# A change to a kernel

A Trainium2 kernel in raw Bass. Each change is traced through the code before it is run; then its result is given, and at the end why.

## The inputs

From the reference program:

~~~python
D_MODEL = 2048
BATCH = 1
SEQ = 256
DEPTH = 2
N_MIXERS = 2
NORM_EPS = 1e-6
ATT_HEADS = 16
ATT_HEAD_DIM = D_MODEL // ATT_HEADS
ATT_WIDTH = ATT_HEADS * ATT_HEAD_DIM
MOBA_BLOCK = 256
MOBA_TOPK = 3
MOBA_QCHUNK = 16
ROPE_THETA = 10000.0
MLSTM_HEADS = 8
MLSTM_V_WIDTH = 2 * D_MODEL
MLSTM_V_DIM = MLSTM_V_WIDTH // MLSTM_HEADS
MLSTM_QK_DIM = MLSTM_V_DIM // 2
MLSTM_QK_WIDTH = MLSTM_HEADS * MLSTM_QK_DIM
MLSTM_CONV = 4
MLSTM_CHUNK = 64
MLSTM_IN_WIDTH = 2 * MLSTM_QK_WIDTH + 3 * MLSTM_V_WIDTH + 2 * MLSTM_HEADS
kernel_name = "hybrid_moba_mlstm_adaln"
_drawn_inputs = setup_inputs
def setup_inputs(seed: int = 0) -> dict:
    key = jax.random.key(seed)
    ks = jax.random.split(key, 16)
    d = D_MODEL
    n_att = (DEPTH + 1) // 2
    n_ml = DEPTH // 2
    nrm = jax.random.normal
    x = nrm(ks[0], (BATCH, SEQ, d), jnp.float32)
    c = nrm(ks[1], (BATCH, d), jnp.float32)
    norm_w = 1.0 + 0.02 * nrm(ks[2], (DEPTH, d), jnp.float32)
    ada_w = nrm(ks[3], (DEPTH, d, 3 * d), jnp.float32) * d ** -0.5
    ada_b = 0.02 * nrm(ks[4], (DEPTH, 3 * d), jnp.float32)
    att_w_in = nrm(ks[5], (n_att, d, 4 * ATT_WIDTH), jnp.float32) * d ** -0.5
    att_q_norm = 1.0 + 0.02 * nrm(ks[6], (n_att, ATT_HEAD_DIM), jnp.float32)
    att_k_norm = 1.0 + 0.02 * nrm(ks[7], (n_att, ATT_HEAD_DIM), jnp.float32)
    att_w_out = nrm(ks[8], (n_att, ATT_WIDTH, d), jnp.float32) * ATT_WIDTH ** -0.5
    mlstm_w_in = nrm(ks[9], (n_ml, d, MLSTM_IN_WIDTH), jnp.float32) * d ** -0.5
    i_bias = 0.1 * nrm(ks[10], (n_ml, MLSTM_HEADS), jnp.float32)
    f_bias = 3.0 + 3.0 * jax.random.uniform(ks[11], (n_ml, MLSTM_HEADS), jnp.float32)
    mlstm_gate_b = jnp.concatenate([i_bias, f_bias], axis=-1)
    mlstm_conv_w = nrm(ks[12], (n_ml, MLSTM_CONV, 2 * MLSTM_QK_WIDTH), jnp.float32) * MLSTM_CONV ** -0.5
    mlstm_norm_w = 1.0 + 0.02 * nrm(ks[13], (n_ml, MLSTM_V_WIDTH), jnp.float32)
    mlstm_w_out = nrm(ks[14], (n_ml, MLSTM_V_WIDTH, d), jnp.float32) * MLSTM_V_WIDTH ** -0.5
    return {"x": x, "c": c, "norm_w": norm_w, "ada_w": ada_w, "ada_b": ada_b,
            "att_w_in": att_w_in, "att_q_norm": att_q_norm, "att_k_norm": att_k_norm,
            "att_w_out": att_w_out, "mlstm_w_in": mlstm_w_in, "mlstm_gate_b": mlstm_gate_b,
            "mlstm_conv_w": mlstm_conv_w, "mlstm_norm_w": mlstm_norm_w, "mlstm_w_out": mlstm_w_out}
def setup_inputs(seed=0):
    import zlib
    import numpy as np
    out = dict(_drawn_inputs(seed))
    spreads = {}
    factors = {'norm_w': 6.063, 'att_q_norm': 8.0, 'att_k_norm': 8.0, 'mlstm_norm_w': 8.0}
    for name, (base, spread) in spreads.items():
        noise = np.random.default_rng([zlib.crc32(name.encode()), seed]).standard_normal(out[name].shape)
        drawn = base * np.exp(spread * noise) if base else spread * noise
        out[name] = __import__('jax').numpy.asarray(drawn.astype(out[name].dtype))
    for name, factor in factors.items():
        out[name] = (out[name] * factor).astype(out[name].dtype)
    return out
~~~

## The kernel

This version passes the check below. Parts that the changes do not touch are left out, as marked.

~~~python
from contextlib import ExitStack
import concourse.bass as bass
from concourse import mybir
ALU = mybir.AluOpType
ACT = mybir.ActivationFunctionType
AX = mybir.AxisListType
F32 = mybir.dt.float32
F32R = mybir.dt.float32r
BF16 = mybir.dt.bfloat16
P = 128
D = 2048
SEQ = 256
NT = SEQ // P
KT = D // P
EPS = 1e-6
H0, HD = 16, 128
G0 = 4
HG = H0 // G0
H1, DK, DV = 8, 256, 512
QK1 = H1 * DK
VW1 = H1 * DV
TAPS = 4
# ... lines 23 to 25 left out
NC = 512
KG = 2
UNIT = KT // KG
BODY = 5 * UNIT
HEAD = 4 * UNIT
LEAD = 5
ADA_SLOTS = 4
# ... lines 33 to 56 left out
NG0 = len(ORDER0)
IN0 = 12
# ... lines 59 to 63 left out
C_ID, C_TRI, C_MASK, C_COS, C_SIN = 0, P, 3 * P, 4 * P, 4 * P + NT * HD
C_ALL = 4 * P + 2 * NT * HD
def build(nc, x, c, norm_w, ada_w, ada_b, att_w_in, att_q_norm, att_k_norm, att_w_out,
# ... lines 67 to 69 left out
    w_in1 = mlstm_w_in[0].rearrange("(t p) n -> p t n", p=P)
# ... lines 71 to 76 left out
    with ctx:
        def sb(name, shape, dt=F32):
            return ctx.enter_context(nc.sbuf_tensor(name, shape, dt))
        raw = sb("raw", [P, LEAD, KG * NC])
        w_hi = sb("w_hi", [P, LEAD, KG * NC], F32R)
        w_lo = sb("w_lo", [P, LEAD, KG * NC], F32R)
        h_hi = sb("h_hi", [P, KT, SEQ], F32R)
        h_lo = sb("h_lo", [P, KT, SEQ], F32R)
# ... lines 85 to 140 left out
        xnT = stream[:].rearrange("p t n -> p (t n)").rearrange("p (k s) -> p k s", s=SEQ)
        cv = part(0, 1024, "p (j t) -> p j t", j=4)
        v1 = part(1024, 1024, "p (t n) -> p t n", t=NT)
        o1 = part(2048, 1024, "p (t n) -> p t n", t=NT)
        z1 = part(3072, 1024, "p (t n) -> p t n", t=NT)
        y1 = part(4096, 1024, "p (t n) -> p t n", t=NT)
        decay = part(5120, 384)
# ... lines 148 to 153 stand in the diff
        e_row = work[0:H1, 2560:2816]
        log_f = work[0:H1, 2816:3072]
        cum_f = work[0:H1, 3072:3328]
        a_row = work[0:H1, 3328:3584]
        m_row = work[0:H1, 3584:3840]
        m_tot = work[0:H1, 3840:4096]
        ident = const[:, C_ID:C_ID + P]
        tri = const[:, C_TRI:C_TRI + SEQ]
# ... lines 162 to 186 left out
        both = [ctx.enter_context(nc.psum_tensor(f"proj{a}", [P, NT, NC], F32)) for a in range(2)]
        mixes = [ctx.enter_context(nc.psum_tensor(f"mix{a}", [P, 2, NC], F32)) for a in range(2)]
        proj = [[both[a][:, t, :] for t in range(NT)] for a in range(2)]
        mix = [mixes[i // 2][:, i % 2, :] for i in range(4)]
        def sem(name):
            return ctx.enter_context(nc.semaphore(name))
        consts_in, rows_in, norms_in, gates_in = (sem(n) for n in (
            "consts_in", "rows_in", "norms_in", "gates_in"))
        x_in, x_again, ones_set, rows_turned = (sem(n) for n in (
            "x_in", "x_again", "ones_set", "rows_turned"))
        cond_ready, rows_out, masks_ready, rope_table = (sem(n) for n in (
            "cond_ready", "rows_out", "masks_ready", "rope_table"))
        pad_zeroed, half_set, hi_ready, lo_ready = (sem(n) for n in (
            "pad_zeroed", "half_set", "hi_ready", "lo_ready"))
        granule_used, ada_tile, ada_bias_in, ada_summed = (sem(n) for n in (
            "granule_used", "ada_tile", "ada_bias_in", "ada_summed"))
        gate_out, mod_out, bias_zeroed, in_evac = (sem(n) for n in (
            "gate_out", "mod_out", "bias_zeroed", "in_evac"))
        out_part, out_evac, xsq_ready, xss_ready = (sem(n) for n in (
            "out_part", "out_evac", "xsq_ready", "xss_ready"))
        xrs_step, xn_act, xn_dve, ht_done = (sem(n) for n in (
            "xrs_step", "xn_act", "xn_dve", "ht_done"))
        h_act, h_ready, rope_part, rope_done = (sem(n) for n in (
            "h_act", "h_ready", "rope_part", "rope_done"))
        qk_rs_step, qkt_done, qkT_ready, s0_done = (sem(n) for n in (
            "qk_rs_step", "qkt_done", "qkT_ready", "s0_done"))
        max_step, p0_ready, inv0_ready, pt0_done = (sem(n) for n in (
            "max_step", "p0_ready", "inv0_ready", "pt0_done"))
        pT0_ready, pv0_done, y_done, yt_done = (sem(n) for n in (
            "pT0_ready", "pv0_done", "y_done", "yt_done"))
        y_hi_ready, y_lo_ready, gate_hi_ready, gate_lo_ready = (sem(n) for n in (
            "y_hi_ready", "y_lo_ready", "gate_hi_ready", "gate_lo_ready"))
        gates_done, g_step, g_act, gate_zeroed = (sem(n) for n in (
            "gates_done", "g_step", "g_act", "gate_zeroed"))
        row_step, a_stored, a_in, bc_masked = (sem(n) for n in (
            "row_step", "a_stored", "a_in", "bc_masked"))
        m_done, mask_step = (sem(n) for n in ("m_done", "mask_step"))
        neg_m_ready, floor_ready, conv_step, qk1_ready = (sem(n) for n in (
            "neg_m_ready", "floor_ready", "conv_step", "qk1_ready"))
        s1_done, d1_ready, p1_ready, den_step = (sem(n) for n in (
            "s1_done", "d1_ready", "p1_ready", "den_step"))
        pt1_done, pT1_ready, pv1_done, sq1_ready = (sem(n) for n in (
            "pt1_done", "pT1_ready", "pv1_done", "sq1_ready"))
        coef_step, y_part, x1_step, x1_chunk = (sem(n) for n in (
            "coef_step", "y_part", "x1_step", "x1_chunk"))
        stored, stream_zeroed, gate_summed = (sem(n) for n in (
# ... lines 233 to 238 stand in the diff
        ada_in = [ctx.enter_context(nc.semaphore(f"ada_in{i}")) for i in range(ADA_SLOTS)]
        def wait(eng, sem, value):
            if not isinstance(value, int) or value > 0:
# ... lines 242 to 249 stand in the diff
        ADA_GATE1 = ADA_GATE0 + 2 * KT
        SUM_AFTER = {10: 1, 21: 2, 36: 3}
        SUM_MOD1 = {70: 4, 86: 5, 96: 6, 110: 7}
        Z_COPIES = ((0, 3), (1, 6), (2, 9), (3, 13))
# ... lines 254 to 257 left out
        def takes0():
            at = {}
            spans = ((-LEAD, 14, KT), (9, 2, 5), (11, 10, 11), (21, 2, 5), (23, 13, 11), (40, 105, 6 * KT))
# ... lines 261 to 276 left out
        def pair0(u, g, r):
            if u == O_:
                a = r // 2 + (g == 0)
            elif g == 0 and u < V_:
                a = u
            elif g == 0 and u == V_:
                return mixes[0]
            elif in_parts(u, g):
                if r < 6 and not (g == 1 and u == Z_ and r >= 4) or (u, g) == (Z_, 0):
                    return mixes[1]
                a = (u, g) == (Z_, 2)
# ... lines 288 to 296 stand in the diff
            if u == O_:
                load_out(sp, w_out0, g, 0, c, r)
            else:
                load_raw(sp, 0, c, w_in0[:, KG * r:KG * r + KG, u * D + g * NC:u * D + (g + 1) * NC])
# ... lines 301 to 308 stand in the diff
            t0 = KG * (q % 2)
            load_raw(sp, it, c, w[:, bass.ds(g * 4 + t0, KG), (q // 2) * NC:(q // 2 + 1) * NC])
        def load_ada(sp, n):
            if n < ADA_GATE0:
# ... lines 313 to 315 left out
            cols = [slice(0, 2), slice(b * NC, (b + 1) * NC)] if kind == MOD else \
                [slice(2, 3), slice(b * 2 * NC, (b + 1) * 2 * NC)]
            if n % KT == 0:
                wait(sp, ada_tile, n - KT + 1)
                bias = ada_bias[0:1] if kind == MOD else ada_bias[0:1].rearrange("p s n -> p (s n)")
                sp.dma_start(bias, ada_rows[layer:layer + 1, cols[0], cols[1]]).then_inc(ada_bias_in, 16)
            wait(sp, ada_tile, n - ADA_SLOTS + 1)
            dst = ada_raw[:, n % ADA_SLOTS]
            if kind == GATE:
                dst = dst.rearrange("p s n -> p (s n)")
            sp.dma_start(dst, ada[layer][:, n % KT, cols[0], cols[1]]).then_inc(ada_in[n % ADA_SLOTS], 16)
        def sp_group1(sp, it, at={}):
            for i in range(BODY):
                if i < HEAD:
# ... lines 330 to 334 left out
        def sp_program(sp):
# ... lines 336 to 349 left out
            for i in range(-LEAD, NG0 - LEAD):
# ... lines 351 to 353 left out
                if i == START:
# ... lines 355 to 358 left out
                    sp.dma_start(gate_w[:], w_in1[:, :, 2 * QK1 + 3 * VW1:]).then_inc(gates_in, 16)
# ... lines 360 to 372 left out
            base = NG0 + HEAD + (H1 - 1) * BODY
            for q in range(UNIT):
                load_out(sp, w_out1, H1 - 1, 0, base + q, q)
            for q in range(CHUNKS):
                sp.wait_ge(out_evac, 2 + CHUNKS * (G0 + H1 - 1) + q + 1)
# ... lines 378 to 380 left out
        def hi(act, it, c):
            act.wait_ge(raw_in[c % LEAD], fills(it, c) * 16)
            wait(act, granule_used, number(it, c) - LEAD + 1)
            act.activation(w_hi[:, c % LEAD, :], raw[:, c % LEAD, :], ACT.Copy).then_inc(hi_ready, 1)
        def norm_act(act, layer):
# ... lines 386 to 394 left out
            for q in range(CHUNKS):
# ... lines 396 to 398 left out
                act.activation(xn[:, 0, q * NC:(q + 1) * NC], stream[:, 0, q * NC:(q + 1) * NC],
                               ACT.Copy, scale=xrs[:, 0:1]).then_inc(xn_act, 1)
# ... lines 401 to 414 left out
        def h_make(act, layer, q):
            act.wait_ge(mod_out, q // 2 + 1 if layer == 0 else 2 * CHUNKS)
            if layer:
                act.wait_ge(ht_done, UNIT + q + 1)
# ... lines 419 to 422 left out
            wait(act, h_ready, UNIT * layer + q - 1)
            for k in range(2):
                kt = 2 * q + k
                src = turn_bank(layer, q)[:, k * SEQ:(k + 1) * SEQ] if layer else xnT[:, kt, :]
                act.activation(h_hi[:, kt, :], src, ACT.Identity, scale=scale_c[:, layer, kt:kt + 1],
                               bias=shift_c[:, layer, kt:kt + 1])
                act.activation(h_full[:, q % 2, k * SEQ:(k + 1) * SEQ], src, ACT.Identity,
                               scale=scale_c[:, layer, kt:kt + 1],
                               bias=shift_c[:, layer, kt:kt + 1]).then_inc(h_act, 1)
        def z_copy(act, j, c):
            act.wait_ge(granule_used, c + 1)
            act.activation(parts[j], mixes[1][:], ACT.Copy).then_inc(z_copied, 1)
# ... lines 435 to 438 left out
        def q_evac(act, g, c):
            wait(act, s0_done, g)
            qk_evac(act, g, 0, c)
        def qk_evac(act, g, u, c):
            act.wait_ge(granule_used, c + 1)
            ps = pair0(u, g, UNIT - 1)
            act.activation(qk_in[:, u].rearrange("p t h d -> p t (h d)"), ps[:], ACT.Copy)
            wait(act, in_evac, in0(g, u) - 1)
# ... lines 447 to 451 left out
            op.then_inc(in_evac, 1)
        def vz_evac(act, g, u, c, dst, func=ACT.Copy):
            act.wait_ge(granule_used, c + 1)
            act.activation(dst, pair0(u, g, UNIT - 1)[:], func).then_inc(in_evac, 1)
        def copy_evac(act, u, end, dst, func=ACT.Copy):
            act.wait_ge(granule_used, end)
            act.activation(dst, both[u % 2][:], func).then_inc(in_evac, 1)
# ... lines 459 to 463 left out
        def exp0(act, g):
            act.wait_ge(max_step, 2 * g + 2)
            for h in range(HG):
                for t in range(NT):
                    a, b = (0, P) if t == 0 else (P, 3 * P)
                    i = t * HG + h
                    op = act.activation(p0[:, h, a:b], mix[h][:, a:b], ACT.Exp, scale=q_scale[:, i:i + 1],
                                        bias=neg_max[:, i:i + 1], accum_out=row_sum[:, i:i + 1])
            op.then_inc(p0_ready, 1)
        def pT0_evac(act, g):
            act.wait_ge(pt0_done, g + 1)
            for i in range(2):
                op = act.activation(pT0[:, 2 * i:2 * i + 2, :], mixes[i][:, :, 0:3 * P], ACT.Copy)
            op.then_inc(pT0_ready, 1)
        def y_hi_act(act, n, scales=None, y_hi=y_hi[:]):
            act.wait_ge(yt_done, n + 1)
            if scales is None:
                op = act.activation(y_hi.rearrange("p (a f) s -> p a (f s)", a=2), mixes[1][:], ACT.Copy)
            else:
                for f in range(4):
                    op = act.activation(y_hi[:, f, :], mix[2 + f // 2][:, (f % 2) * SEQ:(f % 2 + 1) * SEQ], ACT.Copy,
                                        scale=vnorm_c[:, bass.ds(scales * 4 + f, 1)])
            op.then_inc(y_hi_ready, 1)
        def gate_evac(act, bank, b):
# ... lines 488 to 497 stand in the diff
                           ).then_inc(qk1_ready, 1)
        def decay1(act, h):
            if isinstance(h, int) and h == 0:
                act.wait_ge(neg_m_ready, 1)
                act.wait_ge(bc_masked, 1)
            for t in range(NT):
                a, b = (0, P) if t == 0 else (P, 3 * P)
                op = act.activation(decay[:, a:b], a_bc_flat[:, bass.ds(h * 384 + a, b - a)], ACT.Exp,
                                    bias=neg_m_flat[:, bass.ds(h + t * H1, 1)])
            op.then_inc(d1_ready, 1)
        def pT1_evac(act, h):
            act.wait_ge(pt1_done, h + 1)
            act.activation(pT1, mix[1][:, 0:3 * P], ACT.Copy).then_inc(pT1_ready, 1)
        def squares1(act, h):
            act.wait_ge(pv1_done, h + 1)
            for t in range(NT):
                op = act.activation(y1[:, t, :], mix[2 + t][:], ACT.Square, accum_out=ss1[:, t:t + 1])
            op.then_inc(sq1_ready, 1)
# ... lines 516 to 527 stand in the diff
            for i in range(start, n):
                prepare(eng, it, base + i + LEAD)
                for task in tasks.get(i, []):
                    task()
        def merged(*tables):
            out = {}
            for t in tables:
                for i, tasks in t.items():
                    out.setdefault(i, []).extend(tasks)
            return out
        def gate_tasks(fn, places, b0):
            return {p: [lambda j=j, bank=bank: fn(bank, b0 + j)] for j, (p, bank) in enumerate(places)}
        def act_program(act):
            act.wait_ge(consts_in, 16)
            act.activation(mask_b[:], const[:, C_MASK:C_MASK + P], ACT.Copy)
            act.activation(ident_b[:], ident, ACT.Copy).then_inc(masks_ready, 1)
            act.wait_ge(rows_turned, 1)
            act.activation(cond[:], proj[1][0][:, 0:KT], ACT.Silu).then_inc(cond_ready, 1)
# ... lines 546 to 548 left out
            layer0 = merged(
# ... lines 550 to 557 left out
                *[{GROUP0[g] + 7: [lambda g=g: q_evac(act, g, GROUP0[g] + 7)],
# ... lines 559 to 562 left out
                   GROUP0[g] + 27: [lambda g=g: pT0_evac(act, g)]} for g in range(1, G0)],
                {GROUP0[1] + 34: [lambda: y_hi_act(act, 1)], GROUP0[2] + 34: [lambda: y_hi_act(act, 2)],
                 GROUP0[3] + 31: [lambda: vz_evac(act, 3, Z_, GROUP0[3] + 31, z0[3], ACT.Silu)],
                 GROUP0[3] + 34: [lambda: y_hi_act(act, 3, None, y_hi_last)]},
                gate_tasks(lambda bank, b: gate_evac(act, bank, b), SUM_GATE0, 0))
            run(act, hi, 0, 0, NG0, layer0, -LEAD)
            norm_act(act, 1)
# ... lines 570 to 577 stand in the diff
                {1: [lambda: y_hi_act(act, G0, 0)]}, act_group1(act, 1, 0, NG0 + HEAD),
                gate_tasks(lambda bank, b: gate_evac(act, bank, b), SUM_GATE1, CHUNKS + 2)))
            with act.Fori(1, H1 - 2) as it:
                run(act, hi, it, NG0 + HEAD, BODY, merged(
                    {1: [lambda: y_hi_act(act, it + G0, it)]}, act_group1(act, it + 1, it, NG0 + HEAD)))
            it = H1 - 2
            run(act, hi, it, NG0 + HEAD, BODY, merged(
                {1: [lambda: y_hi_act(act, it + G0, it)],
                 34: [lambda: y_hi_act(act, G0 + H1 - 1, H1 - 1, y_hi_last)]},
                act_group1(act, H1 - 1, it, NG0 + HEAD)))
            run(act, hi, 0, NG0 + HEAD + (H1 - 1) * BODY, UNIT - LEAD, {})
        def lo(dve, it, c):
            dve.wait_ge(hi_ready, number(it, c) + 1)
            dve.tensor_tensor(w_lo[:, c % LEAD, :], raw[:, c % LEAD, :], w_hi[:, c % LEAD, :].bitcast(F32),
                              ALU.subtract).then_inc(lo_ready, 1)
        def take_ada(dve, n):
# ... lines 594 to 599 left out
            else:
                if n >= ADA_GATE1:
                    dve.wait_ge(gate_summed, 2 * ((n - ADA_GATE1) // KT + 1))
                else:
                    wait(dve, ada_summed, n // KT - 1)
# ... lines 605 to 618 left out
        def z_add(dve, j, c, sem_, value):
            dve.wait_ge(granule_used, c + 1)
# ... lines 621 to 633 left out
        def h_rest(dve, layer, q):
            dve.wait_ge(h_act, KT * layer + 2 * (q + 1))
            dve.tensor_tensor(h_lo[:, 2 * q:2 * q + 2, :].rearrange("p k t -> p (k t)"), h_full[:, q % 2, :],
                              h_hi[:, 2 * q:2 * q + 2, :].rearrange("p k t -> p (k t)").bitcast(F32),
                              ALU.subtract).then_inc(h_ready, 1)
        def rope_tables(dve):
            dve.wait_ge(norms_in, 48)
            half = HD // 2
# ... lines 642 to 648 left out
        def rope(dve, g, u):
            half = HD // 2
            dve.wait_ge(in_evac, in0(g, u))
            wait(dve, rope_done, 2 * g + u)
            if u == 0:
                wait(dve, pv0_done, g)
            src, dst = qk_in[:, u], rot[:, u]
# ... lines 656 to 687 left out
        def y0_out(dve, g):
            dve.wait_ge(pv0_done, g + 1)
            dve.wait_ge(inv0_ready, g + 1)
            if g == G0 - 1:
                dve.wait_ge(in_evac, IN0)
# ... lines 693 to 702 left out
        def y_lo_dve(dve, n, scales=None, y_hi=y_hi[:], y_lo=y_lo[:]):
# ... lines 704 to 708 left out
            else:
                for f in range(4):
                    src = mix[2 + f // 2][:, (f % 2) * SEQ:(f % 2 + 1) * SEQ]
                    op = dve.scalar_tensor_tensor(out=y_lo[:, f, :], in0=src, scalar=vnorm_c[:, bass.ds(scales * 4 + f, 1)],
                                                  in1=y_hi[:, f, :].bitcast(F32), op0=ALU.mult, op1=ALU.subtract)
            op.then_inc(y_lo_ready, 1)
        def gate_both(q):
            return gate[:, q * NC:(q + 1) * NC].rearrange("p (o n) -> p o n", o=1).to_broadcast([P, NT, NC])
        def out_evac0(dve, o, q, c):
            dve.wait_ge(granule_used, c + 1)
# ... lines 719 to 721 left out
        def out_evac1(dve, o, q, end):
            dve.wait_ge(granule_used, end)
            dve.wait_ge(out_evac, o * CHUNKS + (q + 2))
            dve.tensor_tensor(scaled, both[q % 2][:], gate_both(q), ALU.mult).then_inc(out_part, 1)
            dve.wait_ge(out_part, (o - G0) * CHUNKS + (q + 1))
            x_q = stream[:, :, q * NC:(q + 1) * NC]
            dve.tensor_tensor(x_q, scaled, x_q, ALU.add).then_inc(out_evac, 1)
        def layer0_end(dve, q):
            dve.wait_ge(out_evac, 2 + CHUNKS * (G0 - 1) + q + 1)
            x_q = stream[:, :, q * NC:(q + 1) * NC]
            dve.tensor_tensor(x_q, x_q, gate_both(q), ALU.mult).then_inc(x1_step, 1)
            dve.wait_ge(x1_step, q + 1)
# ... lines 734 to 740 stand in the diff
                if tap == 0:
                    op = dve.tensor_scalar(cv[:, j, :], src, w, None, ALU.mult)
                else:
                    dve.wait_ge(conv_step, h * 16 + (4 * tap + j - 3))
                    op = dve.scalar_tensor_tensor(out=cv[:, j, :], in0=src, scalar=w, in1=cv[:, j, :],
                                                  op0=ALU.mult, op1=ALU.add)
                op.then_inc(conv_step, 1)
        def p1_out(dve, h):
            dve.wait_ge(s1_done, h + 1)
            dve.wait_ge(d1_ready, h + 1)
            for t in range(NT):
                a, b = (0, P) if t == 0 else (P, 3 * P)
                op = dve.scalar_tensor_tensor(out=p1[:, a:b], in0=mix[0][:, a:b], scalar=SCALE1, in1=decay[:, a:b],
                                              op0=ALU.mult, op1=ALU.mult, accum_out=den1[:, t:t + 1])
            op.then_inc(p1_ready, 1)
            dve.wait_ge(p1_ready, h + 1)
            dve.scalar_tensor_tensor(out=inv1, in0=den1, scalar=-1.0, in1=den1, op0=ALU.mult, op1=ALU.max
                                     ).then_inc(den_step, 1)
            dve.wait_ge(den_step, 3 * h + 1)
            if isinstance(h, int) and h == 0:
                dve.wait_ge(floor_ready, 1)
            f = floor_flat[:, :, bass.ds(h, 1)]
            iv = inv1.rearrange("p (t o) -> p t o", o=1)
            dve.tensor_tensor(iv, iv, f, ALU.max).then_inc(den_step, 1)
            dve.wait_ge(den_step, 3 * h + 2)
            dve.reciprocal(inv1, inv1).then_inc(den_step, 1)
        def y1_part(dve, h):
            dve.wait_ge(coef_step, 6 * h + 6)
            dve.wait_ge(in_evac, 4 * h + (IN0 + 3))
            for t in range(NT):
                op = dve.scalar_tensor_tensor(out=y1[:, t, :], in0=mix[2 + t][:], scalar=coef1[:, t:t + 1],
                                              in1=o1[:, t, :], op0=ALU.mult, op1=ALU.mult)
            op.then_inc(y_part, 1)
        def y1_out(dve, h):
            dve.wait_ge(y_part, h + 1)
            dve.wait_ge(in_evac, 4 * h + (IN0 + 4))
            for t in range(NT):
                op = dve.tensor_tensor(y1[:, t, :], y1[:, t, :], z1[:, t, :], ALU.mult)
            op.then_inc(y_done, 1)
# ... lines 780 to 798 left out
        def gates_evac(act):
            act.wait_ge(gates_done, 1)
            act.activation(f_row, mix[0][F_ROW:F_ROW + H1, 0:SEQ], ACT.Identity, bias=gate_b[F_ROW:F_ROW + H1, :])
            act.activation(i_row, mix[0][0:H1, 0:SEQ], ACT.Identity, bias=gate_b[0:H1, :]).then_inc(g_act, 1)
        def gates_log(act):
            act.wait_ge(g_step, 1)
            act.activation(e_row, e_row, ACT.Exp).then_inc(g_act, 1)
            act.wait_ge(g_act, 2)
            act.activation(e_row, e_row, ACT.Ln, bias=ones[0:H1, 0:1]).then_inc(g_act, 1)
        def a_store(act):
            act.wait_ge(row_step, 3)
            act.dma_start(a_dram, a_row).then_inc(a_stored, 16)
        def a_spread(act):
            act.wait_ge(a_stored, 16)
            act.dma_start(a_bc[:, :, P:3 * P], a_dram.rearrange("(o h) n -> o h n", o=1).to_broadcast([P, H1, SEQ])
                          ).then_inc(a_in, 16)
        def floor_exp(act):
            act.wait_ge(m_done, 1)
            act.activation(neg_m_flat, mix[2][:, 0:16], ACT.Copy, scale=-1.0).then_inc(neg_m_ready, 1)
            act.activation(floor_m[:].rearrange("p t h -> p (t h)"), mix[2][:, 16:32], ACT.Exp, scale=-1.0
                           ).then_inc(floor_ready, 1)
        def gates_a(dve):
            dve.wait_ge(g_act, 1)
            dve.scalar_tensor_tensor(out=e_row, in0=f_row, scalar=-1.0, in1=f_row, op0=ALU.mult, op1=ALU.min
                                     ).then_inc(g_step, 1)
        def gates_rows(dve):
            dve.wait_ge(g_act, 3)
            dve.scalar_tensor_tensor(out=log_f, in0=f_row, scalar=0.0, in1=e_row, op0=ALU.min, op1=ALU.subtract
                                     ).then_inc(row_step, 1)
            dve.wait_ge(row_step, 1)
            dve.tensor_tensor_scan(out=cum_f, data0=log_f, data1=log_f, initial=0.0, op0=ALU.add, op1=ALU.min
                                   ).then_inc(row_step, 1)
            dve.wait_ge(row_step, 2)
            dve.tensor_tensor(a_row, i_row, cum_f, ALU.subtract).then_inc(row_step, 1)
            dve.wait_ge(row_step, 3)
            dve.tensor_tensor_scan(out=m_row, data0=a_row, data1=a_row, initial=0.0, op0=ALU.max, op1=ALU.max
                                   ).then_inc(row_step, 1)
            dve.wait_ge(row_step, 4)
            dve.tensor_tensor(m_tot, cum_f, m_row, ALU.add).then_inc(row_step, 1)
        def bc_mask(dve):
            dve.wait_ge(a_in, 16)
            below = const[:, C_MASK:C_MASK + P].rearrange("p (o n) -> p o n", o=1).to_broadcast([P, H1, P])
# ... lines 841 to 848 stand in the diff
            dve.wait_ge(cond_ready, 1)
            for n in range(KT):
                take_ada(dve, n)
                if n == 1:
                    dve.wait_ge(conv_turned, 1)
                    dve.tensor_copy(vnorm_c[:], proj[0][1][:, 128:160])
                    dve.tensor_copy(conv_flat, proj[0][1][:, 0:P]).then_inc(rows_out, 1)
# ... lines 856 to 862 left out
                if n == 9:
                    for q in range(4, UNIT):
                        xnT_copy(dve, q)
            outs = [GROUP0[g + 1] - UNIT for g in (1, 2)] + [LAST0 - UNIT]
            layer0 = merged(
# ... lines 868 to 874 left out
                *[{GROUP0[g] + 8: [lambda g=g: rope(dve, g, 0)], GROUP0[g] + 16: [lambda g=g: rope(dve, g, 1)],
                   GROUP0[g] + 22: [lambda g=g: max0(dve, g)], GROUP0[g] + 25: [lambda g=g: inv0(dve, g)],
                   GROUP0[g] + 32: [lambda g=g: y0_out(dve, g)]} for g in range(1, G0)],
# ... lines 878 to 884 left out
                {LAST0 + 2 * q + 1: [lambda q=q: out_evac0(dve, G0 - 1, q, LAST0 + 2 * q + 1),
                                     lambda q=q: layer0_end(dve, q)] for q in range(CHUNKS)})
            run(dve, lo, 0, 0, NG0, layer0, -LEAD)
            norm_sum(dve, 1)
            norm_scale(dve, 1)
            for q in range(4, UNIT):
# ... lines 891 to 897 stand in the diff
                return {HEAD + 2 * q + 1: [lambda q=q: out_evac1(dve, it + G0, q, number(it, NG0 + HEAD + HEAD + 2 * q + 2))]
                        for q in range(CHUNKS)}
            run(dve, lo, 0, NG0 + HEAD, BODY, merged(
                {1: [lambda: y_lo_dve(dve, G0, 0)], HEAD: [lambda: dve.wait_ge(gate_out, 2 * CHUNKS)]},
                dve_group1(dve, 1, 32), evacs1(0),
                {i: [lambda a=a: take_ada(dve, ADA_GATE1 + KT + a) for a in g] for i, g in AT_GATE1.items()}))
            with dve.Fori(1, H1 - 2) as it:
                run(dve, lo, it, NG0 + HEAD, BODY, merged(
                    {1: [lambda: y_lo_dve(dve, it + G0, it)]}, dve_group1(dve, it + 1, 32), evacs1(it)))
            it = H1 - 2
            run(dve, lo, it, NG0 + HEAD, BODY, merged(
                {1: [lambda: y_lo_dve(dve, it + G0, it)],
                 34: [lambda: y_lo_dve(dve, G0 + H1 - 1, H1 - 1, y_hi_last, y_lo_last)]},
                dve_group1(dve, it + 1, 32), evacs1(it)))
            base = NG0 + HEAD + (H1 - 1) * BODY
            for i in range(UNIT):
                if i < UNIT - LEAD:
                    lo(dve, 0, base + i + LEAD)
                if i % 2:
                    out_evac1(dve, G0 + H1 - 1, i // 2, base + i + 1)
        def gpsimd_program(pool):
# ... lines 919 to 938 left out
            for g in range(G0):
                pool.wait_ge(in_evac, in0(g, 1))
# ... lines 941 to 946 left out
            pool.memset(qk_pad[:, :, 0:TAPS - 1], 0.0).then_inc(pad_zeroed, 1)
# ... lines 948 to 960 left out
        def three(pe, out_, a_hi, a_lo, b_hi, b_lo, start, stop, **kw):
            pe.matmul(out_, a_hi, b_hi, start=start, stop=False, **kw)
            pe.matmul(out_, a_hi, b_lo, start=False, stop=False, **kw)
            return pe.matmul(out_, a_lo, b_hi, start=False, stop=stop, **kw)
        def unit_wait(pe, n, u, o):
            wait(pe, in_evac, n - 1)
            if u < 2:
                pe.wait_ge(out_evac, o * CHUNKS + (1 + u))
        def granule0(pe, c):
            u, g, r = ORDER0[c]
            pe.wait_ge(lo_ready, c + 1)
# ... lines 972 to 976 left out
            for k in range(KG):
                kt = KG * r + k
# ... lines 979 to 982 left out
            op.then_inc(granule_used, 1)
        def claim0(pe, c):
            u, g, r = ORDER0[c]
            if c < START:
                pe.wait_ge(h_ready, r + 1)
# ... lines 988 to 993 left out
            elif u == O_:
                if r % 2 == 0:
                    if r >= 4 or g == G0 - 1:
                        pe.wait_ge(out_evac, g * CHUNKS + r // 2 + 1)
                    elif g == G0 - 2:
                        pe.wait_ge(in_evac, in0(G0 - 1, V_ + r // 2))
                    else:
                        pe.wait_ge(in_evac, in0(g + 1, (Q_, K_)[g] + r // 2))
            elif r == 0:
                if u >= V_:
                    pe.wait_ge(in_evac, in0(g, u - 2))
                elif g == 1:
# ... lines 1006 to 1008 left out
        def granule_in(pe, it, c, u, r, banks=None):
            pe.wait_ge(lo_ready, number(it, c) + 1)
            for k in range(KG):
                kt = KG * r + k
                for t in range(NT):
                    a, b = h_hi[:, kt, t * P:(t + 1) * P], h_lo[:, kt, t * P:(t + 1) * P]
# ... lines 1015 to 1030 stand in the diff
            if q == 0:
                pe.wait_ge(y_lo_ready, o + 1)
            if ps is None:
                ps = both[j % 2]
                if q % 2 == 0:
                    if j < 2 and n is not None:
                        pe.wait_ge(in_evac, n - 1 + j)
                    else:
                        pe.wait_ge(out_evac, o * CHUNKS + (j + 1))
            for k in range(KG):
                f = KG * (q % 2) + k
                for t in range(NT):
                    a, b = y_hi[:, f, t * P:(t + 1) * P], y_lo[:, f, t * P:(t + 1) * P]
                    op = three(pe, ps[:, t, :], a, b, slot(w_hi, c, k), slot(w_lo, c, k), f == 0, f == 3)
            op.then_inc(granule_used, 1)
        def turn_rows(pe):
            pe.wait_ge(consts_in, 16)
            pe.wait_ge(c_in, 32)
            pe.transpose(proj[1][0][:, 0:KT], rows_c, ident[0:KT, 0:KT]).then_inc(rows_turned, 1)
            pe.transpose(proj[0][0][:, 32:64], rows_n, ident[0:32, 0:32]).then_inc(norm_turned, 1)
# ... lines 1051 to 1056 left out
        def turn_x(pe, layer, q):
            pe.wait_ge(xn_act, CHUNKS * layer + q // 2 + 1)
            pe.wait_ge(xn_dve, CHUNKS * layer + q // 2 + 1)
            if layer and q >= 4:
                pe.wait_ge(h_act, KT + 2 * (q - 3))
            for k in range(2):
                for t in range(NT):
                    kt = 2 * q + k
                    op = pe.transpose(turn_bank(layer, q)[:, k * SEQ + t * P:k * SEQ + (t + 1) * P],
                                      xn[:, t, kt * P:(kt + 1) * P], ident)
            op.then_inc(ht_done, 1)
# ... lines 1068 to 1078 left out
        def turn_qk0(pe, g, free, count):
            pe.wait_ge(rope_done, 2 * g + 2)
            wait(pe, y_lo_ready, g)
            pe.wait_ge(free, count)
            if g == 0:
                pe.wait_ge(in_evac, in0(0, V_))
# ... lines 1085 to 1091 left out
        def scores0(pe, g):
            pe.wait_ge(qkT_ready, g + 1)
            for h in range(HG):
# ... lines 1095 to 1098 left out
                op = pe.matmul(mix[h][:, 2 * P:3 * P], ident_b[:], mask_b[:], start=False, stop=True,
                               skip_group_check=True)
# ... lines 1101 to 1107 left out
        def pv0(pe, g):
# ... lines 1109 to 1111 left out
            else:
                pe.wait_ge(in_evac, in0(g, V_))
            v = v_of[g]
            for h in range(HG):
                d = slice(h * HD, (h + 1) * HD)
                pe.matmul(mix[0][:, d], pT0[:, h, 0:P], v[:, 0, d], start=True, stop=True)
                pe.matmul(mix[1][:, d], pT0[:, h, P:2 * P], v[:, 0, d], start=True, stop=False)
                op = pe.matmul(mix[1][:, d], pT0[:, h, 2 * P:3 * P], v[:, 1, d], start=False, stop=True)
            op.then_inc(pv0_done, 1)
        def turn_y(pe, n, y, mods=None):
# ... lines 1122 to 1124 left out
            for f in range(4):
                for t in range(NT):
                    op = pe.transpose(mix[2 + f // 2][:, (f % 2) * SEQ + t * P:(f % 2) * SEQ + (t + 1) * P],
                                      y[:, t, f * P:(f + 1) * P], ident)
# ... lines 1129 to 1131 left out
            sum_(pe, *args)
        def gates1(pe):
            pe.wait_ge(gate_lo_ready, 1)
            for kt in range(KT):
                w = slice(kt * GATE_STEP, kt * GATE_STEP + GATE_M)
# ... lines 1137 to 1144 stand in the diff
                                      row[:, t * P:(t + 1) * P], ident[0:H1, 0:H1])
            op.then_inc(m_done, 1)
        def scores1(pe, h):
            pe.wait_ge(qk1_ready, h + 1)
            if isinstance(h, int) and h == 0:
                pe.wait_ge(g_act, 1)
            else:
                pe.wait_ge(p1_ready, h)
            if isinstance(h, int) and 0 < h < 3:
                pe.wait_ge(gate_out, CHUNKS + 2 * h)
            for a, b, q in ((0, P, slice(0, P)), (P, 3 * P, slice(P, SEQ))):
                for j in range(2):
                    op = pe.matmul(mix[0][:, a:b], cv[:, j, q], cv[:, 2 + j, 0:b - a], start=(j == 0), stop=(j == 1))
            op.then_inc(s1_done, 1)
        def turn_p1(pe, h):
            pe.wait_ge(p1_ready, h + 1)
            for i in range(3):
                op = pe.transpose(mix[1][:, i * P:(i + 1) * P], p1[:, i * P:(i + 1) * P], ident)
            op.then_inc(pt1_done, 1)
        def pv1(pe, h):
            pe.wait_ge(pT1_ready, h + 1)
            pe.wait_ge(in_evac, 4 * h + (IN0 + 2))
            pe.wait_ge(y_lo_ready, h + G0)
            pe.matmul(mix[2][:], pT1[:, 0:P], v1[:, 0, :], start=True, stop=True)
# ... lines 1169 to 1175 stand in the diff
                if u < 4 and r == 0:
                    unit_wait(pe, group * 4 + (IN0 + u), u, o)
                if before and u == 0:
# ... lines 1179 to 1186 stand in the diff
                    task()
        def pe_program(pe):
            turn_rows(pe)
            pe.wait_ge(ones_set, 1)
# ... lines 1191 to 1195 left out
            for q in range(UNIT):
                turn_x(pe, 0, q)
# ... lines 1198 to 1200 left out
            free = [(y_lo_ready, G0 - 1)] * 2 + [(y_lo_ready, G0)] * 2
            sum_free = {10: (z_copied, 3), 21: (z_added, 2), 36: (z_added, 5), 70: (y_lo_ready, 1), 86: (pT0_ready, 2),
                        96: (y_lo_ready, 2), 110: (pT0_ready, 3)}
            layer0 = merged(
# ... lines 1205 to 1215 left out
            for i in range(NG0):
                claim0(pe, i)
                u, g, r = ORDER0[i]
                if u == O_:
                    last = {"y_hi": y_hi_last, "y_lo": y_lo_last} if g == G0 - 1 else {}
                    granule_out(pe, g, 0, i, r, ps=pair0(u, g, r), **last)
                else:
                    granule0(pe, i)
                for task in layer0.get(i, []):
# ... lines 1225 to 1238 stand in the diff
            pe_segment(pe, 0, NG0 + HEAD, 1, G0, merged(
                {1: [lambda: turn_y(pe, G0, y1)]}, pe_group1(pe, 1),
                gate_tasks(lambda bank, b: sum_behind(pe, *free[b - CHUNKS], gate_sum, bank, b),
                           SUM_GATE1, CHUNKS + 2)), True)
            pe.wait_ge(gate_out, 2 * CHUNKS)
            with pe.Fori(1, H1 - 2) as it:
                pe_segment(pe, it, NG0 + HEAD, it + 1, it + G0, merged(
                    {1: [lambda: turn_y(pe, it + G0, y1)]}, pe_group1(pe, it + 1)), True)
            it = H1 - 2
            pe_segment(pe, it, NG0 + HEAD, it + 1, it + G0, merged(
                {1: [lambda: turn_y(pe, it + G0, y1)], 34: [lambda: turn_y(pe, G0 + H1 - 1, y1)]},
                pe_group1(pe, it + 1)), True)
            for q in range(UNIT):
                granule_out(pe, G0 + H1 - 1, 0, NG0 + HEAD + (H1 - 1) * BODY + q, q, None,
# ... lines 1253 to 1271 left out
def _constants():
# ... lines 1273 to 1278 left out
    half = HD // 2
# ... lines 1280 to 1300 left out
~~~

## The check

Each version is built for the chip and then run in the instruction-level simulator with its race detector on. The run must end, and the outputs must be finite and agree with the reference within bounds. A version can fail by a data race, a semaphore race, a deadlock, NaN or inf, wrong values, a read of memory that it has not written, or a refusal by the build. The simulator fills memory that was never written with NaN and refuses most reads of bytes that still belong to an earlier tile. The race detector takes semaphore waits and drains, with what follows from them, as order. Queue order serves between TensorE's matmuls and transposes, except in the row-tile case below; on another engine it does not order a compute instruction's write after an earlier compute instruction's read, whatever the distance. It also counts as data races, when nothing orders them, two engines on one PSUM bank and 32-partition quadrant, reads included; two matmuls from different row tiles of one tiling mode into one bank and quadrant; and two Pool instructions in which different Q7 cores both read or both write the same 16 partitions, the cores being counted from each operand's start partition. A wait on an engine's compute instruction covers its earlier compute instructions. Most reads of SBUF or PSUM bytes last written under another tensor's name are refused, padding included.

## Change 1, to the kernel above

~~~diff
--- before.py
+++ after.py
@@ -148,6 +148,7 @@
         p1 = part(5504, 384)
         pT1 = part(5888, 384)
         a_bc = part(6272, H1 * 384, "p (h n) -> p h n", h=H1)
+        qk_tok = y1
         qk_pad = part(9728, 4 * (SEQ + 3), "p (j t) -> p j t", j=4)
         i_row = work[0:H1, 2048:2304]
         f_row = work[0:H1, 2304:2560]
@@ -233,6 +234,7 @@
             "stored", "stream_zeroed", "gate_summed"))
         xnT_act, xnT_dve, z_copied, z_added, z_ready = (sem(n) for n in (
             "xnT_act", "xnT_dve", "z_copied", "z_added", "z_ready"))
+        qk_turned, qk_padded = (sem(n) for n in ("qk_turned", "qk_padded"))
         c_in, conv_turned, norm_turned = (sem(n) for n in ("c_in", "conv_turned", "norm_turned"))
         norm_out = sem("norm_out")
         raw_in = [ctx.enter_context(nc.semaphore(f"raw_in{i}")) for i in range(LEAD)]
@@ -242,8 +244,15 @@
                 eng.wait_ge(sem, value)
         def number(it, c):
             return it * BODY + c
+        def two_loads(n):
+            later = n - NG0 - HEAD
+            return NG0 <= n < NG0 + UNIT or 0 <= later < (H1 - 1) * BODY and later % BODY < UNIT
         def fills(it, c):
-            return it * (BODY // LEAD) + (c // LEAD + 1)
+            if isinstance(it, int):
+                it, c = 0, number(it, c)
+            same = range(c % LEAD, c + 1, LEAD)
+            body = range(NG0 + HEAD, NG0 + HEAD + UNIT)
+            return it * (BODY // LEAD + sum(n % LEAD == c % LEAD for n in body)) + sum(1 + two_loads(n) for n in same)
         MOD, GATE = 0, 1
         ADA_LATE = 4 * KT
         ADA_GATE0 = ADA_LATE + 4 * KT
@@ -288,9 +297,9 @@
             else:
                 a = u + (g < 3)
             return both[a % 2]
-        def load_raw(sp, it, c, src, tiles=KG):
+        def load_raw(sp, it, c, src):
             wait(sp, lo_ready, number(it, c) - LEAD + 1)
-            sp.dma_start(raw[:, c % LEAD, :].rearrange("p (t n) -> p t n", t=tiles), src
+            sp.dma_start(raw[:, c % LEAD, :].rearrange("p (t n) -> p t n", t=KG), src
                          ).then_inc(raw_in[c % LEAD], 16)
         def load0(sp, c):
             u, g, r = ORDER0[c]
@@ -301,8 +310,11 @@
         def load_in1(sp, h, it, c, i):
             u, t0 = i // UNIT, KG * (i % UNIT)
             if u == 0:
-                half, t0 = i // 4, 2 * KG * (i % 4)
-                load_raw(sp, it, c, w_in1[:, t0:t0 + 2 * KG, bass.ds(h * DK + half * QK1, DK)], 2 * KG)
+                wait(sp, lo_ready, number(it, c) - LEAD + 1)
+                dst = raw[:, c % LEAD, :].rearrange("p (t j n) -> p t j n", t=KG, j=2)
+                for j in range(2):
+                    sp.dma_start(dst[:, :, j, :], w_in1[:, t0:t0 + KG, bass.ds(h * DK + j * QK1, DK)]
+                                 ).then_inc(raw_in[c % LEAD], 16)
             else:
                 load_raw(sp, it, c, w_in1[:, t0:t0 + KG, bass.ds(2 * QK1 + (u - 1) * VW1 + h * DV, NC)])
         def load_out(sp, w, g, it, c, q):
@@ -488,10 +500,13 @@
             act.wait_ge(gate_summed, b + 1)
             act.activation(gate[:, (b % CHUNKS) * NC:(b % CHUNKS + 1) * NC], mix[bank][:], ACT.Copy
                            ).then_inc(gate_out, 1)
-        def conv_in(act, h, end):
+        def qk_copy(act, h, end):
             act.wait_ge(granule_used, end)
-            act.activation(qk_pad[:, :, TAPS - 1:], both[0][:].rearrange("p b (j t) -> p (b j) t", j=2), ACT.Copy
-                           ).then_inc(in_evac, 1)
+            act.activation(qk_tok, both[0][:], ACT.Copy).then_inc(in_evac, 1)
+        def conv_in(act, h):
+            act.wait_ge(qk_turned, h + 1)
+            act.activation(qk_pad[:, :, TAPS - 1:], mixes[1][:].rearrange("p b (j t) -> p (b j) t", j=2), ACT.Copy
+                           ).then_inc(qk_padded, 1)
         def silu_qk(act, h):
             act.wait_ge(conv_step, 16 * h + 16)
             act.activation(cv.rearrange("p j t -> p (j t)"), cv.rearrange("p j t -> p (j t)"), ACT.Silu
@@ -516,12 +531,13 @@
         def act_group1(act, h, it, base):
             def end(u):
                 return number(it, base + UNIT * (u + 1))
-            return {7: [lambda: conv_in(act, h, end(0))],
-                    12: [lambda: silu_qk(act, h)],
+            return {7: [lambda: qk_copy(act, h, end(0))],
+                    8: [lambda: conv_in(act, h)],
+                    13: [lambda: silu_qk(act, h)],
                     14: [lambda: decay1(act, h)],
                     15: [lambda: copy_evac(act, 1, end(1), v1)],
-                    17: [lambda: pT1_evac(act, h)],
-                    19: [lambda: squares1(act, h)],
+                    18: [lambda: pT1_evac(act, h)],
+                    20: [lambda: squares1(act, h)],
                     23: [lambda: copy_evac(act, 2, end(2), o1, ACT.Sigmoid)],
                     31: [lambda: copy_evac(act, 3, end(3), z1, ACT.Silu)]}
         def run(eng, prepare, it, base, n, tasks, start=0):
@@ -570,8 +586,8 @@
             for q in range(4, UNIT):
                 h_make(act, 1, q)
             run(act, hi, 0, NG0, HEAD, merged(
-                {5: [lambda: gates_evac(act), lambda: gates_log(act)], 6: [lambda: a_store(act)],
-                 7: [lambda: a_spread(act)], 10: [lambda: floor_exp(act)]},
+                {8: [lambda: gates_evac(act), lambda: gates_log(act)], 9: [lambda: a_store(act)],
+                 10: [lambda: a_spread(act)], 12: [lambda: floor_exp(act)]},
                 act_group1(act, 0, 0, NG0),
                 gate_tasks(lambda bank, b: gate_evac(act, bank, b), SUM_GATE1, CHUNKS)))
             run(act, hi, 0, NG0 + HEAD, BODY, merged(
@@ -734,7 +750,7 @@
             dve.tensor_tensor(x_q, x_q, ada_raw[:, q], ALU.add).then_inc(x1_chunk, 1)
         def conv(dve, h, tap):
             if tap == 0:
-                dve.wait_ge(in_evac, 4 * h + (IN0 + 1))
+                dve.wait_ge(qk_padded, h + 1)
             for j in range(4):
                 w = conv_flat[:, bass.ds(h * (2 * TAPS) + ((j // 2) * (QK1 // P) + j % 2) * TAPS + tap, 1)]
                 src = qk_pad[:, j, tap:tap + SEQ]
@@ -841,8 +857,8 @@
             dve.tensor_tensor(a_bc[:, :, 0:P], a_bc[:, :, P:2 * P], below, ALU.add)
             dve.tensor_tensor(a_bc[:, :, 2 * P:3 * P], a_bc[:, :, 2 * P:3 * P], below, ALU.add).then_inc(bc_masked, 1)
         def dve_group1(dve, h, y_at):
-            return merged({8 + tap: [lambda tap=tap: conv(dve, h, tap)] for tap in range(TAPS)},
-                          {14: [lambda: p1_out(dve, h)], 24: [lambda: y1_part(dve, h)], y_at: [lambda: y1_out(dve, h)]})
+            return merged({9 + tap: [lambda tap=tap: conv(dve, h, tap)] for tap in range(TAPS)},
+                          {15: [lambda: p1_out(dve, h)], 25: [lambda: y1_part(dve, h)], y_at: [lambda: y1_out(dve, h)]})
         def dve_program(dve):
             dve.wait_ge(norm_turned, 1)
             dve.tensor_copy(norm_c[:], proj[0][0][:, 32:64]).then_inc(norm_out, 1)
@@ -891,7 +907,7 @@
                 h_rest(dve, 1, q)
             dve.wait_ge(pad_zeroed, 1)
             run(dve, lo, 0, NG0, HEAD, merged(
-                {5: [lambda: gates_a(dve)], 6: [lambda: gates_rows(dve)], 9: [lambda: bc_mask(dve)]},
+                {8: [lambda: gates_a(dve)], 9: [lambda: gates_rows(dve)], 13: [lambda: bc_mask(dve)]},
                 dve_group1(dve, 0, 31),
                 {i: [lambda a=a: take_ada(dve, ADA_GATE1 + a) for a in g] for i, g in AT_GATE1.items()}))
             def evacs1(it):
@@ -1015,16 +1031,6 @@
                     op = three(pe, (banks or proj[u % 2])[t][:], a, b, slot(w_hi, c, k), slot(w_lo, c, k),
                                kt == 0, kt == KT - 1)
             op.then_inc(granule_used, 1)
-        def granule_qk1(pe, it, c, r):
-            pe.wait_ge(lo_ready, number(it, c) + 1)
-            for k in range(2 * KG):
-                kt = 2 * KG * (r % 4) + k
-                for j in range(2):
-                    w = slice(k * DK + j * P, k * DK + (j + 1) * P)
-                    op = three(pe, proj[0][r // 4][:, j * SEQ:(j + 1) * SEQ], w_hi[:, c % LEAD, w],
-                               w_lo[:, c % LEAD, w], h_hi[:, kt, :], h_lo[:, kt, :],
-                               kt == 0 and j == 0, kt == KT - 1, skip_group_check=True)
-            op.then_inc(granule_used, 1)
         def granule_out(pe, o, it, c, q, n=None, y_hi=y_hi, y_lo=y_lo, ps=None):
             j = q // 2
             pe.wait_ge(lo_ready, number(it, c) + 1)
@@ -1137,8 +1143,17 @@
                 op = three(pe, mix[0][0:GATE_M, 0:SEQ], gate_hi[:, w], gate_lo[:, w], h_hi[:, kt, :], h_lo[:, kt, :],
                            kt == 0, kt == KT - 1)
             op.then_inc(gates_done, 1)
+        def turn_qk1(pe, h):
+            pe.wait_ge(in_evac, 4 * h + (IN0 + 1))
+            pe.wait_ge(y_lo_ready, h + G0)
+            for j in range(4):
+                for t in range(NT):
+                    op = pe.transpose(mix[2 + j // 2][:, (j % 2) * SEQ + t * P:(j % 2) * SEQ + (t + 1) * P],
+                                      qk_tok[:, t, j * P:(j + 1) * P], ident)
+            op.then_inc(qk_turned, 1)
         def turn_m(pe):
             pe.wait_ge(row_step, 5)
+            pe.wait_ge(qk_padded, 1)
             for i, row in enumerate((m_row, m_tot)):
                 for t in range(NT):
                     op = pe.transpose(mix[2][:, (i * NT + t) * H1:(i * NT + t + 1) * H1],
@@ -1169,7 +1184,8 @@
             pe.matmul(mix[3][:], pT1[:, P:2 * P], v1[:, 0, :], start=True, stop=False)
             pe.matmul(mix[3][:], pT1[:, 2 * P:3 * P], v1[:, 1, :], start=False, stop=True).then_inc(pv1_done, 1)
         def pe_group1(pe, h):
-            return {14: [lambda: scores1(pe, h)], 17: [lambda: turn_p1(pe, h)], 19: [lambda: pv1(pe, h)]}
+            return {8: [lambda: turn_qk1(pe, h)], 15: [lambda: scores1(pe, h)], 18: [lambda: turn_p1(pe, h)],
+                    20: [lambda: pv1(pe, h)]}
         def pe_segment(pe, it, base, group, o, tasks, out_too, before=None):
             for i in range(BODY if out_too else HEAD):
                 u, r = i // UNIT, i % UNIT
@@ -1179,8 +1195,6 @@
                     before(i)
                 if u == 4:
                     granule_out(pe, o, it, base + i, r, group * 4 + (IN0 + 4))
-                elif u == 0:
-                    granule_qk1(pe, it, base + i, r)
                 else:
                     granule_in(pe, it, base + i, u, r)
                 for task in tasks.get(i, []):
@@ -1225,14 +1239,14 @@
                     task()
             pe.wait_ge(gate_out, CHUNKS)
             def rest_of_h(i):
-                for q in {1: [4, 5], 2: [6, 7]}.get(i, []):
-                    turn_x(pe, 1, q)
-                pe.wait_ge(h_ready, UNIT + min(UNIT, 2 * (i + 1)))
+                if 0 < i < 5:
+                    turn_x(pe, 1, i + 3)
+                pe.wait_ge(h_ready, UNIT + i + 1)
             for q in range(4):
                 turn_x(pe, 1, q)
             free = [(p1_ready, 1), (pT1_ready, 1), (p1_ready, 2), (pT1_ready, 2)]
             pe_segment(pe, 0, NG0, 0, G0, merged(
-                {4: [lambda: gates1(pe)], 10: [lambda: turn_m(pe)]},
+                {7: [lambda: gates1(pe)], 12: [lambda: turn_m(pe)]},
                 pe_group1(pe, 0),
                 gate_tasks(lambda bank, b: sum_behind(pe, *free[b - CHUNKS], gate_sum, bank, b),
                            SUM_GATE1, CHUNKS)), False, rest_of_h)
~~~

### Trace

Step 1. Hunks in order.
- `qk_tok = y1`: a second name for part 4096..5119, shape [P, 2, 512].
- Semaphores `qk_turned` and `qk_padded`.
- `two_loads` and `fills`: new expected counts for `raw_in[0..4]`.
- `load_raw` loses `tiles`. `load_in1` issues two DMAs per qk granule.
- ACT: `qk_copy` (both[0] to `qk_tok`), and `conv_in` now reads mixes[1]. Slots shift: silu 13, pT1 18, squares 20, gates 8/9/10/12.
- DVE: `conv` waits on `qk_padded`. Slots: taps 9..12, p1 15, y1_part 25, gates 8/9, bc_mask 13.
- PE: `granule_qk1` removed, `turn_qk1` added (banks mix[2], mix[3]), `turn_m` gets a wait, slots 8/15/18/20, `rest_of_h` respread, gates1 at 7, turn_m at 12.

Step 2. Load layout. `dst` is [P, 2, 2, 256]. DMA j fills `dst[:, :, j, :]` from columns `h * DK + j * QK1`. For each k, a 512-wide row is therefore q(256) then k(256). Granule r carries kt 2r and 2r+1, which is what `granule_in` takes. The two destinations are disjoint. Eight granules cover kt 0..15, with start at kt 0 and stop at kt 15.

Step 3. Counts. Do `fills` values match the DMAs? The qk granules are NG0..NG0+7 and, for `later = n - NG0 - HEAD`, those with `later % 40 < 8` below 280, which are heads 1..7. The tail output granules start at later = 280 and are single. In the loop, one iteration adds 40/5 = 8 fills plus the doubles of the same residue among eight consecutive n. Since 40 is a multiple of 5, residues repeat. For c reaching later 44, `same` includes doubles 40..44, correct for the next head. With it = 6 the integer branch is used, and later 280..284 count once.
The DMA page warns about DMAs sharing one semaphore, where a later one's early increments fill the count. Here `hi` waits for the full total of both, and the next fill of the slot waits on `lo_ready` first, so no partial sum satisfies it.

Step 4. Data path. `both[0][:, t, :]` holds token block t against 512 q/k columns. `turn_qk1` writes block j to `mix[2 + j // 2]` at `(j % 2) * SEQ + t * P`. `conv_in` reads `mixes[1]` as (b j) t, so row j is channel block j over 256 tokens. The `conv_flat` index uses `j // 2` for q or k and `j % 2` for the block, and scores use cv 0,1 for q and 2,3 for k. Values agree. The transposes are fp32 with a fp32 identity into fp32 PSUM, and the copies are by ACT, which may read PSUM.

Step 5. Is `y1` free when `qk_copy` writes it? For h ≥ 1 its last reader is `turn_y` at PE slot 1. ACT waits `granule_used` for slot 7, a later PE instruction, so the transpose is covered, and through it the DVE `y1_out`. After `turn_qk1`, the next writer is `squares1`, which waits `pv1_done`, issued later on PE. For h = 0, granule NG0+7 needs its `lo`, which DVE issues after `h_rest` 4..7 and after `pad_zeroed`. Older DVE and Pool work is therefore covered, and all `turn_x` are earlier on PE.
One remainder: `gates1` is now a task after granule 7, so this write is not ordered after it. It matters only if `gate_hi` or `gate_lo` lies in part 4096..5119, and those declarations are left out.

Step 6. Banks mix[2] and mix[3]. `turn_qk1` waits `y_lo_ready` ≥ h + 4. That is the DVE read of the previous `turn_y`; it takes `y_hi` as `in1`. Its wait on `y_hi_ready` is in left-out lines. For h = 0, layer-1 turn banks are released by `h_act`, hence `h_ready` 16. ACT then reads both banks in `conv_in`. Next writers: `turn_m` waits `qk_padded` 1, and `pv1` waits `pT1_ready`, a later ACT instruction. `floor_exp` reads mix[2] before that ACT instruction too. No pair is left open.

Step 7. `qk_pad` and `cv`. Can head h overwrite taps of h-1 still being read? `qk_turned` follows `y_lo_ready` h+4, a DVE instruction after those taps, so no. `cv` tap 0 waits `qk_padded`, which follows PE past `scores1(h-1)`. `decay1` overwrites `decay` after `conv_step` 16h+16, which is past DVE's old p1_out. The DVE wait on in_evac is replaced by a stricter chain, not lost.

Step 8. both[0] reuse. Unit 2 requires in_evac 4h+13, the increment of `qk_copy`. Unit 0 requires 4h+11 and out_evac 4o+1. The count of four in_evac per head is unchanged, since `conv_in` no longer increments it.

Step 9. `rest_of_h` by hand. Slot 0: h_ready 9. Slot 1: turn 4, which needs h_act 18, then h_ready 10. Slot 4: turn 7, h_act 24, h_ready 13. Slot 5 needs hi for NG0+5, which ACT issues after h_make 7; all turns are out by slot 4, and hi/lo for slots 0..4 were issued by the layer-0 run. Slot 7: h_ready 16, then gates1 with the whole of h. No cycle. Granule r needs kt up to 2r+1, and h_ready 8+r+1 covers it.

Step 10. Slot ordering in group 0. ACT 7 copies after granule 7. PE 7 runs gates1. ACT 8 does hi 13 (needs granule 8, whose unit wait is in_evac 12), gates_evac, then gates_log with DVE 8, then conv_in, with PE 8 turn_qk1 needing in_evac 13 and y_lo_ready 4. DVE 9 gates_rows needs g_act 3, then tap 0. ACT 9 and 10 store and spread. PE 12 turn_m needs row_step 5; ACT 12 floor_exp follows it. DVE 13 bc_mask needs a_in. ACT 13 silu needs DVE 12, ACT 14 needs bc_masked. DVE 15 lo 20 needs hi 20 from ACT 15, whose wait is granule 15. PE 15 scores needs ACT 13, and DVE p1 needs ACT 14. PE 18, ACT 18, PE 20 and ACT 20 follow. No backward wait.

Step 11. Middle body (h = 3) and last (h = 7). turn_y 1, y_lo 1, turn_qk1 8 waits y_lo_ready 7 and 11, which are reached. Slot 34 of the last body reads y1 after its y1_out.

Step 12. Gate sums wait on `p1_ready` 1 and `pT1_ready` 1. `SUM_GATE1` places are left out. A place at 14 (bank 0) or 17 (bank 1) would now precede scores1 or turn_p1 and deadlock. The 16 ada tiles before them do not fix a place in the printed lines.

Step 13. The two new semaphores bring about a hundred against the 256 on the core, of which some are reserved. The rows at work 2048..4095 do not meet 4096..5119, and they are read before o1 and z1 are written at 23 and 31: PE reads precede end(2), and the store is awaited by `a_spread`.

Step 14. Forecast: no printed line yields a fault. Residual risks are the unseen `SUM_GATE1` places and the placement of the gate weights. The riskiest new access is ACT writing `qk_tok` over `y1`, closed by `act.wait_ge(granule_used, end)`, which follows `turn_y` on PE. A pass is expected.

Verdict before the run: it passes the check (chance of passing: 80 in 100).

### Result

The version passed the check. It also gave the right result on a Trainium2 chip.

## Why change 1 passed

A near version deadlocked:

~~~text
DeadlockException: Deadlock detected!
simulate(): machine quiescent with 41 timeline(s) still parked — deadlock:
  core 0 I-10412: parked on SemWait { wait: SyncWait { sync_type: semaphore, id: 125, ant_name: Some("out_evac"), wait_mode: sem_ge_imm, wait_value: Some(44), wait_reg: None }, receive_overhead_ns: 29 }
  core 0 I-1043
~~~

From that version to this one:

~~~diff
--- before.py
+++ after.py
@@ -249,4 +249,6 @@
             return NG0 <= n < NG0 + UNIT or 0 <= later < (H1 - 1) * BODY and later % BODY < UNIT
         def fills(it, c):
+            if isinstance(it, int):
+                it, c = 0, number(it, c)
             same = range(c % LEAD, c + 1, LEAD)
             body = range(NG0 + HEAD, NG0 + HEAD + UNIT)
~~~

The change gives each query/key granule two DMAs on one `raw_in` semaphore, so `hi` must wait for exact totals. The tightest place is the last unrolled body, `it = H1 - 2` = 6. `hi` runs five granules ahead, so at i = 35..39 it prepares offsets 40..44 past `NG0 + HEAD`. For it = 0..5 those are the next head's doubled loads. For it = 6 they are 280..284, the single output loads of the tail, because `later < (H1 - 1) * BODY` ends at 280.

`it, c = 0, number(it, c)` hands `two_loads` the real number. Without it, offsets 40..44 count double and `hi` waits for one load more than arrives. The slot's next load waits in `load_raw` for that granule's `lo_ready`, so a cycle closes.

The near run fits. DVE sticks in `lo` at i = 35, before the `out_evac1` task for q = 1, leaving `out_evac` at 2 + 40 + 1 = 43. At i = 38 `granule_out` has o = 10, j = 3 and waits for 44. The message names no engine; the parked wait is likely this PE one. The rule, that a wait above every reachable increment never ends, comes from the code and the message. The skill page on DMA semaphores supports waiting for the full total of both loads.

The trace in hindsight. The forecast was right. Step 3 decided it: it worked the last unrolled body by hand ("With it = 6 the integer branch is used, and later 280..284 count once"), exactly where the near version deadlocks, and it closed the shared-semaphore hazard with the full total. 

Steps 5, 6 and 12 rested partly on left-out lines: the place of `gate_hi` and `gate_lo`, the `y_hi_ready` wait, and the `SUM_GATE1` places. The pass settles for the checker that no race or deadlock arises there.

To carry over. When some loads of a ring slot become two DMAs on one semaphore, recount the expected total by hand for the look-ahead granules of the last unrolled iteration, where the next unit's loads may be single again.
